# A change to a kernel

A Trainium2 kernel in Tile. Each change is traced through the code before it is run; then its result is given, and at the end why.

## The inputs

From the reference program:

~~~python
D_MODEL = 1024
BATCH = 1
SEQ = 1024
DEPTH = 2
GRID_W = 64
CTX_LEN = 256
HEAD_DIM = 64
SWA_HEADS = 6
SWA_KV_HEADS = 2
WINDOW = 128
GLB_HEADS = 6
GLB_KV_HEADS = 2
MLA_HEADS = 4
MLA_NOPE_DIM = 64
MLA_ROPE_DIM = 32
MLA_V_DIM = 64
MLA_Q_RANK = 256
MLA_KV_RANK = 128
MIX_WIDTH = (SWA_HEADS + GLB_HEADS) * HEAD_DIM + MLA_HEADS * MLA_V_DIM
BLOCK = 128
ROPE_THETA = 10000.0
N_EXPERTS = 16
N_GROUPS = 4
EXPERTS_PER_GROUP = N_EXPERTS // N_GROUPS
TOPK_GROUPS = 1
GROUP_SCORE_TOPK = 2
TOP_K = 2
D_EXPERT = 512
D_SHARED = 512
MOE_BLOCK = 128
EPS = 1e-6
NEG_INF = -1e30
IN_SPLIT_SIZES = (SWA_HEADS * HEAD_DIM, SWA_KV_HEADS * HEAD_DIM, SWA_KV_HEADS * HEAD_DIM,
                  GLB_HEADS * HEAD_DIM, GLB_KV_HEADS * HEAD_DIM, GLB_KV_HEADS * HEAD_DIM,
                  MLA_Q_RANK, MLA_KV_RANK, MLA_ROPE_DIM)
IN_WIDTH = sum(IN_SPLIT_SIZES)
IN_SPLIT_POINTS = tuple(int(p) for p in np.cumsum(IN_SPLIT_SIZES)[:-1])
_drawn_inputs = setup_inputs
def setup_inputs(seed: int = 0) -> dict:
    key = jax.random.key(seed)
    ks = jax.random.split(key, 26)
    L, D, E = DEPTH, D_MODEL, N_EXPERTS
    def nrm(k, shape, s):
        return jax.random.normal(k, shape, jnp.float32) * s
    return {
        "x": nrm(ks[0], (BATCH, SEQ, D), 1.0),
        "c": nrm(ks[1], (BATCH, D), 1.0),
        "ctx": nrm(ks[2], (BATCH, CTX_LEN, D), 1.0),
        "c_ctx": nrm(ks[3], (D,), 1.0),
        "w_mod": nrm(ks[4], (L, D, 6 * D), 0.5 * D ** -0.5),
        "b_mod": nrm(ks[5], (L, 6 * D), 0.02),
        "norm_mix_g": 1.0 + nrm(ks[6], (L, D), 0.1),
        "norm_ffn_g": 1.0 + nrm(ks[7], (L, D), 0.1),
        "w_in": nrm(ks[8], (L, D, IN_WIDTH), D ** -0.5),
        "w_out": nrm(ks[9], (L, MIX_WIDTH, D), MIX_WIDTH ** -0.5),
        "swa_sink": nrm(ks[10], (L, SWA_HEADS), 0.5),
        "glb_q_gain": 1.0 + nrm(ks[11], (L, HEAD_DIM), 0.1),
        "glb_k_gain": 1.0 + nrm(ks[12], (L, HEAD_DIM), 0.1),
        "mla_q_gain": 1.0 + nrm(ks[13], (L, MLA_Q_RANK), 0.1),
        "mla_w_uq": nrm(ks[14], (L, MLA_Q_RANK, MLA_HEADS * (MLA_NOPE_DIM + MLA_ROPE_DIM)), MLA_Q_RANK ** -0.5),
        "mla_kv_gain": 1.0 + nrm(ks[15], (L, MLA_KV_RANK), 0.1),
        "mla_w_ukv": nrm(ks[16], (L, MLA_KV_RANK, MLA_HEADS * (MLA_NOPE_DIM + MLA_V_DIM)), MLA_KV_RANK ** -0.5),
        "router_w": nrm(ks[17], (D, E), D ** -0.5),
        "router_bias": nrm(ks[18], (E,), 0.01),
        "exp_w_gate": nrm(ks[19], (L, E, D, D_EXPERT), D ** -0.5),
        "exp_w_up": nrm(ks[20], (L, E, D, D_EXPERT), D ** -0.5),
        "exp_w_down": nrm(ks[21], (L, E, D_EXPERT, D), D_EXPERT ** -0.5),
        "shr_w_gate": nrm(ks[22], (L, D, D_SHARED), D ** -0.5),
        "shr_w_up": nrm(ks[23], (L, D, D_SHARED), D ** -0.5),
        "shr_w_down": nrm(ks[24], (L, D_SHARED, D), D_SHARED ** -0.5),
        "final_norm_g": 1.0 + nrm(ks[25], (D,), 0.1),
    }
def setup_inputs(seed=0):
    import zlib
    import numpy as np
    out = dict(_drawn_inputs(seed))
    spreads = {}
    factors = {'swa_sink': 8.0, 'glb_q_gain': 5.028, 'glb_k_gain': 6.778, 'mla_q_gain': 4.125}
    for name, (base, spread) in spreads.items():
        noise = np.random.default_rng([zlib.crc32(name.encode()), seed]).standard_normal(out[name].shape)
        drawn = base * np.exp(spread * noise) if base else spread * noise
        out[name] = __import__('jax').numpy.asarray(drawn.astype(out[name].dtype))
    for name, factor in factors.items():
        out[name] = (out[name] * factor).astype(out[name].dtype)
    return out
~~~

## The kernel

This version passes the check below. Parts that the changes do not touch are left out, as marked.

~~~python
import heapq
from contextlib import ExitStack
import numpy as np
import concourse.bass as bass
import concourse.tile as tile
from concourse import mybir
F32 = mybir.dt.float32
F32R = mybir.dt.float32r
BF16 = mybir.dt.bfloat16
I32 = mybir.dt.int32
AF = mybir.ActivationFunctionType
OP = mybir.AluOpType
AX = mybir.AxisListType
ET = mybir.EngineType
PSUM = bass.MemoryType.PSUM
DRAM = bass.MemoryType.DRAM
P = 128
D = 1024
KD = D // P
DEPTH = 2
NB = 10
NCB = 2
T = NB * P
CTX = NCB * P
E = 16
CAP = 256
OVF = 18
NSLOT = E * CAP + OVF * P
# ... lines 29 to 37 left out
WO_LOAD = 100.0
WO_POOL = (2, 3)
WOUT = {"start": 25.0, "block": 11.6, "load": 14.0, "y": 8.0, "trans": 6.0}
# ... lines 41 to 43 left out
CELLS = 36
RAWS = 8
OV = [(*x, u) for x in [("gu", i) for i in range(4)] + [("d", i) for i in range(2)] for u in range(2)]
# ... lines 47 to 91 left out
class Plan:
    def __init__(self, room):
        self.room, self.ops, self.taken = dict(room), [], dict.fromkeys(room, 0)
    def add(self, eng, dur, run, at, after=(), take=(), give=()):
        o = dict(eng=eng, dur=dur, run=run, at=at, after=list(after), take=take, give=list(give), then=[], has={})
        for t, n in take:
            o["has"][t] = range(self.taken[t], self.taken[t] + n)
            self.taken[t] += n
        self.ops.append(o)
        return o
    def order(self):
        room, ready, events, seq, now, order = self.room, {}, [], 0, 0.0, []
        live = {t: [] for t in room}
# ... lines 105 to 116 left out
        while len(order) < len(self.ops) or events:
# ... lines 118 to 138 left out
            while events and events[0][0] <= now + 1e-9:
                _, _, what, i = heapq.heappop(events)
# ... lines 141 to 156 left out
class Net:
    def __init__(self, tc, I, out, dbg=None):
        self.tc, self.nc, self.I, self.out, self.dbg = tc, tc.nc, I, out, dbg or {}
        self.es = ExitStack()
    def pool(self, es, name, bufs=1, space=None, **kw):
# ... lines 162 to 165 left out
        return es.enter_context(self.tc.tile_pool(name=name, bufs=bufs, **kw))
    def t(self, pool, tag, shape, dt=F32, bufs=None):
        kw = {} if bufs is None else {"bufs": bufs}
        return pool.tile(list(shape), dt, name=tag, tag=tag, **kw)
    def split(self, hi, lo, src):
        self.nc.scalar.copy(hi, src)
        self.nc.vector.tensor_tensor(lo, src, hi.bitcast(F32), op=OP.subtract)
    def mm3(self, ps, ah, al, bh, bl, start, stop):
        mm = self.nc.tensor.matmul
        mm(ps, ah, bh, start=start, stop=False)
        mm(ps, ah, bl, start=False, stop=False)
        mm(ps, al, bh, start=False, stop=stop)
# ... lines 178 to 184 left out
    def const(self, pool, first, last, q=None):
# ... lines 186 to 192 left out
    def setup(self):
        nc, I = self.nc, self.I
# ... lines 195 to 233 left out
        self.h2 = d("h2", [T + P, D])
        self.S = []
        for l in range(DEPTH):
            self.S.append(dict(
# ... lines 238 to 240 left out
                h2=self.h2, f=d(f"f{l}", [T + P, D]), tok=d(f"tok{l}", [NSLOT, 2], F32)))
    def mod_steps(self, pool, ps, l, c0, wtile, q):
        nc, I = self.nc, self.I
        W = MW
        st = {}
        def load(z):
            w = st[z] = wtile()
            nc.sync.dma_start(w[:], I["w_mod"][l, z * 512:(z + 1) * 512, c0:c0 + W].rearrange("(k p) n -> p k n", p=P))
        def first():
# ... lines 250 to 270 left out
    def first_mods(self, pool, hp, ps, st, w_load, w_split):
        nc, I = self.nc, self.I
# ... lines 273 to 276 left out
        todo = [(seg, i * W) for seg in (1, 0) for i in range(n)]
# ... lines 278 to 282 left out
        ld = []
        def load():
            if len(ld) == len(todo):
                w_load()
                return w_load()
            seg, at = todo[len(ld)]
            c0 = seg * D + at
            w = self.t(pool, "wmod", [P, KD, W], bufs=3)
            src = I["w_mod"][0, :, c0:c0 + W].rearrange("(k p) n -> p k n", p=P)
            nc.sync.dma_start(w[:, 0:4], src[:, 0:4])
            nc.sync.dma_start(w[:, 4:8], src[:, 4:8])
            ld.append(w)
        def first(i):
# ... lines 296 to 304 left out
        for i, (seg, at) in enumerate(todo):
# ... lines 306 to 327 left out
    def mrow(self, pool, tag, l, seg, s, bufs=1):
# ... lines 329 to 347 left out
    def gather(self, pool, l, b, bufs=1, q=None):
        S, q = self.S[l], q or self.nc.sync
# ... lines 350 to 356 left out
    def prefetch(self, l):
        nc = self.nc
        pool = self.pool(self.pre_es, "pre", side="right")
        last = l == DEPTH - 1
        rows = {"gate": self.mod[l][5][0 if last else 1, :]}
        if last:
            rows["fg"] = self.I["final_norm_g"]
        else:
            rows["A"], rows["B"] = (self.mod[l + 1][seg][1, :] for seg in (1, 0))
        for b in (NCB, NCB + 1) if last else (0,):
            t = self.pre[b] = self.t(pool, f"x{b}", [P, D])
            nc.sync.dma_start(t[:], self.S[l]["x"][b])
        for n, r in rows.items():
            t = self.pre[n] = self.t(pool, n, [P, D])
            nc.sync.dma_start(t[:], r.partition_broadcast(P))
# ... lines 372 to 387 left out
    def projections(self, l, es):
        nc, I, tc = self.nc, self.I, self.tc
        S = self.S[l]
        pp = self.pool(es, "qkvp", space=PSUM)
        PSB = {"tp": 2, "qkv": 4, "aux": 2}
        ps = lambda s, tag, shape: s.t(pp, tag, shape, bufs=PSB[tag])
        wp = self.pool(es, "qkvw")
        rp = self.pool(es, "qkvr")
        hp = self.pool(es, "qkvh")
        psm = lambda tag: self.t(pp, {"m1": "tp", "m2": "aux"}[tag], [P, 512], bufs=2)
        st = {}
        wh, wl, raw, split = {}, {}, [], []
# ... lines 400 to 421 left out
        def w_split(n):
            while len(split) < min(n + 1, NW):
# ... lines 424 to 426 left out
                hi = self.t(wq if i else wp, f"wh{i}", [P, w], F32R)
                lo = slot((i - 1) % 9, F32R)
# ... lines 429 to 441 left out
        def fetch(b):
            lat = b >= NCB
            s = 0 if lat else 1
            if l and b == 0:
                st.update(self.pre)
            if b == NCB:
                if l:
                    st["gate"] = self.mrow(hp, "gate", l - 1, 5, s)
                st["A"] = self.mrow(hp, "A", l, 1, s)
                st["B"] = self.mrow(hp, "B", l, 0, s)
            if l == 0:
                x = self.t(hp, "x", [P, D], bufs=1)
                src = I["x"][0, (b - NCB) * P:(b - NCB + 1) * P] if lat else I["ctx"][0, b * P:(b + 1) * P]
                nc.scalar.dma_start(x[:], src)
                return x, st["A"], st["B"]
            return (*self.gather(hp, l - 1, b, q=nc.scalar if b == 1 else nc.sync), st["gate"], st["A"], st["B"])
        first = fetch(0)
# ... lines 459 to 468 left out
        def fronts(b, f):
# ... lines 470 to 474 left out
            def two():
# ... lines 476 to 483 left out
            hT = [None, None]
# ... lines 485 to 492 left out
        def product(b, g, hT, half, pt=None):
# ... lines 494 to 510 left out
        def ahead(n):
            while done["load"] < min(n, 2 * nmods):
                mods[done["load"] // 2][0](done["load"] % 2)
                done["load"] += 1
        def mod_slot():
            i = done["first"]
            if i > nmods or not nmods:
                return
            ahead(2 * i + 3)
# ... lines 520 to 523 left out
            ahead(2 * i + 5)
            done["first"] += 1
        with tc.manual_schedule(engines={ET.PE, ET.Activation, ET.DVE, ET.Pool}):
            hT, fr = fronts(0, first)
            for i, f in enumerate(fr):
                f()
                w_split(i - 1)
            nxt = nxt or fetch(1)
            old = new = None
            for b in range(NB + 1):
                old, new = new, self.block_qkv(hp, ps, l, b, mla_w, gq, gm) if b < NB else None
                if b + 1 < NB:
                    hT2, fr = fronts(b + 1, nxt)
                for i in range(8):
                    g, half = divmod(i, 2)
                    if b == 0:
                        w_split(i + 3)
                    if new:
                        if half:
                            product(b, g, hT, 1, pt)
                        else:
                            pt = product(b, g, hT, 0)
                    if b and not half:
                        mod_slot()
                    if i >= 6 and b + 1 < NB:
# ... lines 549 to 552 left out
                    if new and half:
                        new["ev"][g](pt)
                    if i in (0, 2, 4) and b + 1 < NB:
# ... lines 556 to 558 left out
                if b + 1 < NB:
                    hT = hT2
                if b + 2 < NB:
                    nxt = fetch(b + 2)
            while nmods and done["first"] <= nmods:
                mod_slot()
    def block_qkv(self, hp, ps, l, b, mla_w, gq, gm):
        nc, S = self.nc, self.S[l]
        lat = b >= NCB
        kv_only = l == DEPTH - 1 and not lat
        j = b - NCB
# ... lines 570 to 575 left out
        lo = 256 if kv_only else 0
        k0 = lo // P
# ... lines 578 to 655 left out
        def latT():
            lt = d["lt"]
            t = d["latT"] = self.t(hp, "sT", [P, 2, 4, P], F32R, bufs=2)
            tp = ps(self, "aux", [P, 4, P])
# ... lines 660 to 662 left out
        def mla():
# ... lines 664 to 666 left out
            if not kv_only:
                MQ = d["MQ"] = self.t(hp, "MQ", [P, 4, 96], bufs=1)
                pq = ps(self, "aux", [P, 512])
# ... lines 670 to 672 left out
            pk = ps(self, "aux", [P, 512])
# ... lines 674 to 688 left out
        def spill(dst, n, r, srcs):
            HT = self.t(hp, "sT", [P, 2, 4, P], F32R, bufs=2)[0:r]
            tp = ps(self, "aux", [P, 4, P])
            for a, src in enumerate(srcs):
# ... lines 693 to 709 left out
    def attention(self, l, yT, kq, w, wo_load, wo_split):
        nc, I = self.nc, self.I
        es = ExitStack()
        with es:
# ... lines 714 to 720 left out
            self.half, self.turn = self.t(pp, "c", [P, 2, CTX], bufs=1), 0
            plan = Plan(BUFS)
            with self.tc.manual_schedule(engines={ET.PE, ET.Activation, ET.DVE, ET.Pool}):
                at, y = self.ctx_plan(plan, ap, pp, l, yT, sk) if l < DEPTH - 1 else (0.0, {})
                at, wo = self.latent_plan(plan, ap, pp, l, yT, sk, at, y, wo_load, wo_split)
                self.wout_plan(plan, ap, pp, l, yT, w, at, y, wo)
                plan.run()
                b0 = 0 if l < DEPTH - 1 else NCB
                nc.scalar.activation(self.sc[:, b0:NB], self.sc[:, b0:NB], AF.Sigmoid)
            if b0:
                nc.vector.memset(self.sc[:, 0:b0], 0.5)
    def latent_plan(self, plan, ap, pp, l, yT, sk, at, y, wo_load, wo_split):
# ... lines 733 to 736 left out
        def load(h, at):
            new = h % 3 == 0 or h >= 12
            L[h] = {}
            kq = lambda: self.load_head(l, h, L, l and h == heads[0])
            v = lambda: self.load_values(ap, l, h, L)
            kq = plan.add("DMA", 2.0 if not new else 5.0 if h < 12 else 5.5, kq, at, loads[heads[heads.index(h) - 1]] if h != heads[0] else [],
                          [("Q", 1)] + ([("K", 1)] if new else []))
            v = plan.add("DMA", 1.8 if new else 0.0, v, at, [kq], [("V", 1)] if new else [])
            loads[h] = kq, v
            users[h] = {"K": [], "V": []}
        load(heads[0], at)
        for n, h in enumerate(heads):
            scores, prods = [], []
            if n < 15:
                load(heads[n + 1], at)
            for r in ((2, 6), (6, 10)):
                u = span(h)
                Pd, norms = {}, {}
                for i, qb in enumerate(range(*r)):
                    q = self.softmax(ap, pp, l, h, qb, L, Pd, sk)
                    t = at + i * u / 4
                    s = [plan.add("PE", d, f, t + j * PRI["step"], loads[h][0:1], [(q["bank"][j], 1)] + ([] if j else [("st", 1)]))
                         for j, (d, f) in enumerate(q["score"])]
                    m = []
                    for j, (d, f) in enumerate(q["max"]):
                        m.append(plan.add("DVE", d, f, t + j * PRI["step"] + PRI["max"], [s[j]] + (m[-1:] if h < 6 else []),
                                          [("sm", 1)] if h < 6 and j == 0 else [], [(q["bank"][j], 1)] if h < 6 else []))
                    if q["top"]:
                        m = [plan.add("DVE", 0.07, q["top"], t + PRI["max"], m)]
                    e = []
                    for j, (d, f) in enumerate(q["exp"]):
                        e.append(plan.add("Activation", d, f, t + PRI["exp"] + j * PRI["step"], m + e[-1:],
                                          [] if j else [("P", 1)], [("sm" if h < 6 else q["bank"][j], 1)]))
                    if q["sum"]:
                        e = [plan.add("DVE", 0.07, q["sum"], t + PRI["norm"], e)]
# ... lines 772 to 777 stand in the diff
                for b in range(*r):
                    y.setdefault(b, []).append(out)
            k0 = h - h % 3 if h < 12 else h
            users[k0]["K"] += scores
            users[k0]["V"] += prods
            plan.add(None, 0.0, None, 0.0, scores, [], [("Q", 1)])
            if h >= 12 or h % 3 == 2:
                for x in "KV":
# ... lines 786 to 792 stand in the diff
                t = at + PRI["lag"] + 2 * k + j
                a = plan.add("Activation", 0.9, hi, t, [ld] + wo, [] if j else [("KQ"[k % 2], 1)])
                e, d = ("Pool", 2.4) if k in WO_POOL else ("DVE", 1.14)
                wo = [plan.add(e, d, lo, t, [a] + wo)]
            parts.append(wo[0])
        if l == 0:
            for i, t in enumerate((self.h2, self.S[0]["f"], self.S[1]["f"])):
# ... lines 800 to 806 stand in the diff
        L = {}
        for g in range(3):
            heads = range(6 * g, min(6 * g + 6, 16))
            def load(g=g):
                L[g] = self.load_ctx(ap, l, g)
            ld = plan.add("DMA", 6.0, load, at - 10.0, ends[-1:], [("K", 1), ("Q", 1), ("V", 1)])
            ends.append(ld)
            scores, prods = [], []
            for h in heads:
                q = self.ctx_head(ap, pp, yT, h, L, g, sk, py)
                s = plan.add("PE", 0.65 if g == 2 else 0.43, q["score"], at, [ld], [("s", 1), ("st", 1)])
                m = plan.add("DVE", 0.85 if g == 0 else 0.6, q["max"], at + 0.6, [s])
                e = plan.add("Activation", 1.0, q["exp"], at + PRI["exp"], [m], [("P", 1)], [("s", 1)])
                v = plan.add("DVE", 0.3 if g == 0 else 0.1, q["inv"], at + 4.0, [e])
                n = plan.add("Pool", 0.95, q["norm"], at + 4.0, [v], [], [("st", 1)])
                t = plan.add("PE", 0.43, q["trans"], at + 6.0, [n], [("tp", 1)], [("P", 1)])
                a = plan.add("Activation", 0.48, q["hi"], at + 6.5, [t], [("pt", 1)])
                b = plan.add("DVE", 0.6, q["lo"], at + 7.0, [a], [], [("tp", 1)])
                p = plan.add("PE", 0.43, q["prod"], at + 8.0, [b] + prods[-1:], [] if h % 2 else [("py", 1)], [("pt", 1)])
                scores.append(s)
                prods.append(p)
                if h % 2:
                    z = [plan.add("Activation", 0.48, q["out"][0], at + 9.0, [p], [("yt", 1)])]
                    z.append(plan.add("DVE", 0.6, q["out"][1], at + 9.0, [p] + z, [], [("py", 1)]))
                    y.append(plan.add("Pool", 1.3, q["out"][2], at + 10.0, z, [], [("yt", 1)]))
# ... lines 832 to 834 left out
        return at, {b: y[:] for b in range(NCB)}
    def load_head(self, l, h, L, first=False):
        nc, S = self.nc, self.S[l]
        dma = nc.sync.dma_start
        cut = (0, 7 * P, T) if first else (0, T)
        a0 = CTX if l == DEPTH - 1 else 0
        new = h % 3 == 0 or h >= 12
        K = L[h]["K"] = self.t(self.kq, "K", [P, 2, T], F32R, bufs=BUFS["K"]) if new else L[h - 1]["K"]
        Q = L[h]["Q"] = self.t(self.kq, "Q", [P, 2, T], F32R, bufs=BUFS["Q"])
# ... lines 844 to 858 left out
    def load_values(self, ap, l, h, L):
# ... lines 860 to 862 left out
        V = L[h]["V"] = self.t(ap, "V", [P, NB, P], F32R, bufs=BUFS["V"])
        self.nc.sync.dma_start(V[:].bitcast(F32), self.S[l]["v"][h // 3 if h < 12 else h - 8])
    def load_ctx(self, ap, l, g, q=None):
        nc, S = self.nc, self.S[l]
        dma = (q or nc.sync).dma_start
        flat = lambda t: t[:].rearrange("p a b -> p (a b)")
        K = flat(self.t(self.kq, "K", [P, 2, T], F32R, bufs=2))
        Q = flat(self.t(self.kq, "Q", [P, 2, T], F32R, bufs=2))
        V = flat(self.t(ap, "V", [P, NB, P], F32R, bufs=2))
        t = slice(0, CTX)
        if g < 2:
            nk = 2
            K = K[:, 0:4 * CTX].rearrange("p (v z t) -> p v z t", v=2, z=2)
            Q = Q[:, 0:6 * CTX].rearrange("p (h t) -> p h t", t=CTX)
# ... lines 877 to 883 left out
        else:
            nk = 4
            K = K[:, 0:8 * CTX].rearrange("p (v z t) -> p v z t", v=4, z=2)
            Q = Q[:, 0:8 * CTX].rearrange("p (v z t) -> p v z t", v=4, z=2)
# ... lines 888 to 890 left out
        V = V[:, 0:nk * CTX].rearrange("p (v b d) -> p v b d", v=nk, b=NCB)
        dma(V.bitcast(F32), S["v"][2 * g:2 * g + nk, :, 0:NCB].rearrange("v p b d -> p v b d"))
        return K, Q, V
    def ctx_head(self, ap, pp, yT, h, L, g, sk, py):
# ... lines 895 to 898 left out
        def score():
            K, Q, _ = L[g]
            mm = nc.tensor.matmul
            d["l"] = self.t(pp, "s", [P, 512], bufs=BUFS["s"])[:].rearrange("p (b k) -> p b k", b=NCB)
            for b in range(NCB):
# ... lines 904 to 914 left out
        def exp():
            st = d["st"]
            p = d["p"] = self.t(ap, "P", [P, T], bufs=BUFS["P"])[:, 0:2 * CTX].rearrange("p (b k) -> p b k", b=NCB)
            for b in range(NCB):
# ... lines 919 to 927 left out
        def norm():
            p = d["p"]
            nc.gpsimd.tensor_tensor(p, p, d["st"][:, 6:8, None].to_broadcast([P, NCB, CTX]), op=OP.mult)
        def trans():
            tp = d["tp"] = self.t(pp, "tp", [P, 4, P], bufs=BUFS["tp"])
            for kb in range(NCB):
                for b in range(NCB):
                    nc.tensor.transpose(tp[:, NCB * kb + b], d["p"][:, b, kb * P:kb * P + P], self.ident)
        def hi():
            d["pt"] = self.t(ap, "pt", [P, 2, 4, P], F32R, bufs=BUFS["pt"])
            nc.scalar.copy(d["pt"][:, 0], d["tp"][:])
        def lo():
            nc.vector.tensor_tensor(d["pt"][:, 1], d["tp"][:], d["pt"][:, 0].bitcast(F32), op=OP.subtract)
        z = h % 2
        def prod():
# ... lines 943 to 945 left out
            for kb in range(NCB):
                for i in range(2):
                    nc.tensor.matmul(o, L[g][2][:, u, kb], d["pt"][:, i, NCB * kb:NCB * kb + NCB],
# ... lines 949 to 954 left out
        def add():
            for a in range(2):
                c = slice(a * CTX, (a + 1) * CTX)
                nc.gpsimd.tensor_tensor(yT[64 * a:64 * a + 64, h // 2, 0:CTX], d["yt"][:, 0, c], d["yt"][:, 1, c], op=OP.add)
        return {"score": score, "max": top, "exp": exp, "inv": inv, "norm": norm, "trans": trans, "hi": hi, "lo": lo,
                "prod": prod, "out": (out0, out1, add)}
    def softmax(self, ap, pp, l, h, qb, L, Pd, sk):
# ... lines 962 to 965 left out
        if swa:
            k0, k1 = P * max(NCB, qb - 1), P * min(NB, qb + 2)
# ... lines 968 to 974 left out
        def product(dst, a, b):
            K, Q = L[h]["K"], L[h]["Q"]
# ... lines 977 to 982 left out
        def score(i):
# ... lines 984 to 988 left out
            else:
                s = self.half[:, self.turn, 0:b - a]
# ... lines 991 to 996 left out
        def top(i):
# ... lines 998 to 1006 left out
            cut = [a, CTX, b] if qb == NCB and a < CTX else [a, b]
            for x, y in zip(cut, cut[1:]):
                m = x + P if qb == NCB and x >= CTX else x
# ... lines 1010 to 1039 left out
        step = lambda f, ds: [(x, lambda i=i: f(i)) for i, x in enumerate(ds)]
        return {"score": step(score, [0.44 if swa and x > 256 else mm(x) for x in n]),
                "max": step(top, [dve(x) + 0.1 * (swa and qb == NCB) for x in n]), "top": None if swa else top_all,
                "exp": step(exp, [act(w)] if swa else [act(x) for x in n]),
                "bank": ["s" if x > CTX else "c" for x in n], "sum": None if swa else total, "inv": inv, "norm": (0.07 + 0.00173 * w, norm)}
    def pv_plan(self, plan, ap, pp, yT, h, r, L, load, Pd, norms, at, span):
# ... lines 1046 to 1048 left out
        tiles = []
        for kb in range(NB):
            a, b = (max(q0, kb - 1), min(q1, kb + 2)) if h < 6 and kb >= NCB else (q0, q1)
# ... lines 1052 to 1055 left out
        def trans(i):
            kb, a, b = tiles[i]
            tp = st["tp", i] = self.t(pp, "tp", [P, 4, P], bufs=BUFS["tp"])
            for qb in range(a, b):
                p, k0 = Pd[qb]
                c = kb * P if kb < NCB else CTX + kb * P - k0
                nc.tensor.transpose(tp[:, qb - a], p[:, c:c + P], self.ident)
        def hi(i):
# ... lines 1064 to 1066 left out
        def lo(i):
# ... lines 1068 to 1074 left out
            nc.tensor.matmul(st["py"][:, (a - q0) * P:(b - q0) * P], L[h]["V"][:, kb], st[i][:, z, 0:b - a],
                             start=(i == z == 0), stop=stop)
# ... lines 1077 to 1081 left out
        def add():
            z = 64 * (h % 2)
            yt = st["yt"]
            nc.gpsimd.tensor_tensor(yT[z:z + 64, h // 2, q0 * P:q1 * P], yt[:, 0, 0:w], yt[:, 1, 0:w], op=OP.add)
# ... lines 1086 to 1101 left out
    def wout_load(self, l, pool, kq):
        raw = [self.t(pool, f"wo{i}", [P, D]) for i in range(KD)]
        w = []
        hi = {}
        def load(k):
            for i in (2 * k, 2 * k + 1):
                self.nc.scalar.dma_start(raw[i][:], self.I["w_out"][l, i * P:(i + 1) * P])
        def split(k, j):
# ... lines 1110 to 1116 left out
            def low():
                h, lo = w[i]
# ... lines 1119 to 1122 left out
    def wout_plan(self, plan, ap, pp, l, yT, w, at, y, wo):
        nc, I, S = self.nc, self.I, self.S[l]
        mm = nc.tensor.matmul
        rows, row_ops = {}, {}
        def row(n, seg, s, at, tag, after=()):
            def load():
                if tag == "V":
                    t = self.t(ap, "V", [P, NB, P], F32R, bufs=BUFS["V"])[:].rearrange("p a b -> p (a b)").bitcast(F32)
                elif tag == "yt":
                    t = self.t(ap, "yt", [P, 2, 512], bufs=BUFS["yt"])[:].rearrange("p a b -> p (a b)")
                elif tag == "P":
                    t = self.t(ap, "P", [P, T], bufs=BUFS["P"])[:]
                else:
                    t = self.t(self.wop, tag, [P, D])[:]
                rows[n, s] = t[:, 0:D]
                nc.sync.dma_start(rows[n, s], self.mod[l][seg][s, :].partition_broadcast(P))
# ... lines 1139 to 1152 left out
    def wout_block(self, plan, ap, pp, l, yT, w, b, at, y, wo, rows, row_ops, late):
        nc, I, S = self.nc, self.I, self.S[l]
# ... lines 1155 to 1158 left out
        def load():
            d["x"] = tp()
            if l == 0:
                src = I["x"][0, (b - NCB) * P:(b - NCB + 1) * P] if b >= NCB else I["ctx"][0, b * P:(b + 1) * P]
            else:
                src = S["x"][b]
            nc.sync.dma_start(d["x"], src)
# ... lines 1166 to 1170 left out
        def product(n, kp):
# ... lines 1172 to 1174 left out
            for k in (2 * kp, 2 * kp + 1):
                hi, lo = (x[:, n * 512:(n + 1) * 512] for x in w[k])
# ... lines 1177 to 1180 left out
        def add(n):
            x = d["x"][:, n * 512:(n + 1) * 512]
            nc.gpsimd.tensor_tensor(x, x, d["g", n], op=OP.add)
# ... lines 1184 to 1202 left out
        def hi(g):
            d["hT", g] = self.t(ap, "pt", [P, 2, 4, P], F32R, bufs=BUFS["pt"])
            nc.scalar.copy(d["hT", g][:, 0], d["tp", g][:])
        def lo(g):
            nc.vector.tensor_tensor(d["hT", g][:, 1], d["tp", g][:], d["hT", g][:, 0].bitcast(F32), op=OP.subtract)
# ... lines 1208 to 1225 left out
        ld = plan.add("DMA", 2.0, load, at - WOUT["load"], [], [("P", 1)])
        yh = plan.add("Activation", 0.9, yhi, at - WOUT["y"], y, [("P", 2)])
        yl = plan.add("DVE", 1.14, ylo, at - WOUT["y"], [yh])
        mms, adds = [yl], []
        for n in range(2):
            for kp in range(KD // 2):
                mms = [plan.add("PE", 1.3, lambda n=n, kp=kp: product(n, kp), at + 5 * n + 1.3 * kp, mms + [wo[kp]],
                                [] if kp else [("s", 1)])]
            g = plan.add("DVE", 0.6, lambda n=n: gated(n), at + 5.2 * (n + 1), mms + [row_ops["gate", s]], [("sm", 1)], [("s", 1)])
            adds.append(plan.add("Pool", 1.15, lambda n=n: add(n), at + 5.2 * (n + 1), [g, ld], [], [("sm", g)]))
        plan.add(None, 0.0, None, 0.0, mms, [], [("P", yh)])
        if b == NCB - 1:
# ... lines 1238 to 1240 left out
        def rest(nxt):
            t = at + 11.0
            sx = plan.add("Pool", 1.04, store, t + 2.5, adds)
            sq = plan.add("Activation", 1.05, square, t, adds, [("P", 1), ("st", 1)])
            r = plan.add("DVE", 0.07, mean, t, [sq])
            r = plan.add("Pool", 0.46, root, t, [r])
            nm = plan.add("DVE", 2.5, norm, t + 1.0, [r, row_ops["A", s], row_ops["B", s]], [], [("st", sq)])
            plan.add(None, 2.0, None, 0.0, [nm, sx], [], [("P", ld)])
            sh = plan.add("Pool", 1.04, store_h, t + 4.0, [nm])
            los, tr = [], []
            for g in range(2):
                tr.append(plan.add("PE", 0.44, lambda g=g: trans(g), t + WOUT["trans"] + g, [nm], [("tp", 1)]))
                x = plan.add("Activation", 0.48, lambda g=g: hi(g), t + WOUT["trans"] + g, tr[-1:], [("pt", 1)])
                los.append(plan.add("DVE", 0.6, lambda g=g: lo(g), t + WOUT["trans"] + g, [x], [], [("tp", 1)]))
            plan.add(None, 2.0, None, 0.0, tr + [sh], [], [("P", sq)])
            t += WOUT["trans"] + 4.0
            rt = plan.add("PE", 0.9, router, t, los, [("c", 1)], [("pt", 2)])
            c = plan.add("Activation", 0.16, logits1, t, [rt], [("sm", 1)])
            x = plan.add("PE", 0.06, logits2, t, [c], [], [("sm", c)])
            x = plan.add("Activation", 0.08, logits3, t, [x], [("st", 1)])
            plan.add("DVE", 0.1, logits4, t, [x], [], [("c", 1), ("st", x)])
        return rest
    def route(self, l, rt, ps):
        nc = self.nc
        S = self.S[l]
        V, G = nc.vector, nc.gpsimd
        b0 = NCB if l == DEPTH - 1 else 0
        nb = NB - b0
        self.const(rt, "tok", "none")
        c = self.c
        sc = self.sc[:, b0:NB]
# ... lines 1272 to 1313 left out
        for j in range(2):
            V.tensor_copy(tw[:, :, j, 0], c["tok"][:, b0:NB])
# ... lines 1316 to 1319 left out
        p1 = ps(self, "tp", [P, nb, E])
        nc.tensor.matmul(p1[:], self.trib[:], A[:], start=True, stop=True)
        p2 = ps(self, "tp", [P, nb, E])
# ... lines 1323 to 1340 left out
        for i, s in enumerate((1, 2, 4, 8)):
# ... lines 1342 to 1374 left out
        slot = self.t(rt, "slot", [P, nb, 2], I32)
# ... lines 1376 to 1387 left out
        pt = ps(self, "tp", [P, 4, P])
        for j in range(2):
            nc.tensor.transpose(pt[:, j, 0:nt], zr[:, :, j], self.ident[0:nt, 0:nt])
        self.gidx = self.t(self.rtp, "gidx", [P, nt + 1], I32)
        V.memset(self.gidx[:, nt:], 0)
        V.tensor_copy(self.gidx[:, 0:nt], pt[:, 0, 0:nt])
# ... lines 1394 to 1396 left out
    def cell(self, wp, n, dt=F32R):
        return self.t(wp, f"c{n}", [P, 1024], dt)
    def load_half(self, w, kind, i, u, src):
        if kind == "gu":
# ... lines 1401 to 1404 left out
    def gu_mm(self, g, hT, w, kps=range(4)):
        for kp in kps:
            for m in range(2):
                for k2 in range(2):
                    k = 2 * kp + k2
                    c = slice(k2 * 512, (k2 + 1) * 512)
                    hi, lo = w[kp][m]
                    self.mm3(g[m][:], hT[:, 0, k], hT[:, 1, k], hi[:, c], lo[:, c], k == 0, k == KD - 1)
    def d_mm(self, o, aT, w, ns=range(2)):
        for n in ns:
            for k in range(4):
                c = slice(k % 2 * 512, (k % 2 + 1) * 512)
                hi, lo = w[n][k // 2]
                self.mm3(o[n][:], aT[:, 0, k], aT[:, 1, k], hi[:, c], lo[:, c], k == 0, k == 3)
    def act(self, hp, g):
        a = self.t(hp, "a", [P, 512], bufs=2)
        self.nc.scalar.activation(a[:], g[0][:], AF.Silu)
        self.nc.vector.tensor_tensor(a[:], g[1][:], a[:], op=OP.mult)
        return a
    def actT(self, hp, ps, a):
        tp = ps(self, "tp", [P, 4, P])
        for k in range(4):
            self.nc.tensor.transpose(tp[:, k], a[:, k * P:(k + 1) * P], self.ident)
        aT = self.t(hp, "aT", [P, 2, 4, P], F32R, bufs=2)
        self.split(aT[:, 0], aT[:, 1], tp[:])
        return aT
    def y_out(self, hp, l, o, idx, w):
# ... lines 1432 to 1434 left out
        self.nc.gpsimd.indirect_dma_start(
            out=self.S[l]["f"][:, :], out_offset=bass.IndirectOffsetOnAxis(ap=idx, axis=0),
            in_=y[:], in_offset=None, compute_op=OP.add)
    def moe(self, l):
        nc, I, tc = self.nc, self.I, self.tc
        S = self.S[l]
        last = l == DEPTH - 1
        b0 = NCB if last else 0
        es = ExitStack()
        with es:
            pp = self.pool(es, "moep", space=PSUM)
            wp = self.pool(es, "moew")
            hp = self.pool(es, "moeh")
            PSB = {"tp": 2, "g": 2, "u": 2, "o": 2}
            ps = lambda s, tag, shape: s.t(pp, tag, shape, bufs=PSB[tag])
            two = lambda: (ps(self, "g", [P, 512]), ps(self, "u", [P, 512]))
            outp = lambda: (ps(self, "o", [P, 512]), ps(self, "o", [P, 512]))
            def fetch(src=None, idx=None, hr=None):
                hr = hr or self.t(hp, "hr", [P, D], bufs=2)
                if idx is None:
                    nc.sync.dma_start(hr[:], src)
                else:
                    nc.gpsimd.indirect_dma_start(out=hr[:], out_offset=None, in_=S["h2"][:, :],
                                                 in_offset=bass.IndirectOffsetOnAxis(ap=idx, axis=0))
                return hr
            def hidden(hr):
                hT = self.t(hp, "hT", [P, 2, KD, P], F32R, bufs=2)
                def half(g):
                    tp = ps(self, "tp", [P, 4, P])
                    for j in range(4):
                        k = 4 * g + j
                        nc.tensor.transpose(tp[:, j], hr[:, k * P:(k + 1) * P], self.ident)
                    self.split(hT[:, 0, 4 * g:4 * g + 4], hT[:, 1, 4 * g:4 * g + 4], tp[:])
                return hT, half
            def both(hr):
                hT, half = hidden(hr)
                half(0)
                half(1)
# ... lines 1473 to 1490 stand in the diff
                    self.load_half(raws[-1][2], kind, i, u, shr if e < 0 else srcs[e])
            def piece(n=1):
                for _ in range(n):
                    if raws and len(free) > 1:
                        x, c, r = raws.pop(0)
                        held[x] = [free.pop(0), free.pop(0)]
                        hi, lo = W[x] = [self.cell(wp, m) for m in held[x]]
                        self.split(hi[:], lo[:], r[:])
                        free.append(c)
                    top_up()
            def release(kind, e, n):
                for i in range(n):
                    for u in range(2):
                        free.extend(held[kind, e, i, u])
                top_up()
            gus = lambda e: [[W["gu", e, i, u] for u in range(2)] for i in range(4)]
            ds_ = lambda e: [[W["d", e, i, u] for u in range(2)] for i in range(2)]
            rt_es = ExitStack()
            rt = self.pool(rt_es, "route")
            sh = {}
            def sh_out(b, o, n):
                c = slice(n * 512, n * 512 + 512)
                if n == 0:
                    sh[0] = self.t(hp, "y", [P, D], bufs=2)
                    nc.scalar.copy(sh[0][:, c], o[n][:])
                else:
                    nc.vector.tensor_copy(sh[0][:, c], o[n][:])
# ... lines 1518 to 1582 stand in the diff
            for t in o:
                nc.tensor.matmul(t[:], lhs, rhs, start=True, stop=True)
        hT = {(0, i): both(hr[i]) for i in range(2)}
        piece(8)
        a, vals = {}, {}
        for e in range(E + 1):
            more = e + 1 < E
            if e < E:
                vals[e] = nc.values_load(self.flag[0:1, e:e + 1], engines=[ET.PE], min_val=0, max_val=1,
                                         skip_runtime_bounds_check_because="a comparison's result")
            if more:
                hr = [fetch(idx=self.gidx[:, 2 * e + 2 + i:2 * e + 3 + i]) for i in range(2)]
            if e < E:
                w = gus(e)
                g = two()
                self.gu_mm(g, hT[e, 0], w, [0])
                piece(2)
                self.gu_mm(g, hT[e, 0], w, [1])
            aT = []
            if e:
                aT.append(self.actT(hp, ps, a[e - 1, 0]))
            piece(2)
            if e < E:
                self.gu_mm(g, hT[e, 0], w, [2])
            if e:
                aT.append(self.actT(hp, ps, a[e - 1, 1]))
            piece(2)
            if e < E:
                self.gu_mm(g, hT[e, 0], w, [3])
                a[e, 0] = self.act(hp, g)
                g = two()
                for arm in tc.Switch({ET.PE: vals[e]}, 2):
                    if arm:
                        self.gu_mm(g, hT[e, 1], w)
                    else:
                        skip(g, hT[e, 1][:, 0, 0], w[0][0][0][:, 0:512])
# ... lines 1619 to 1625 stand in the diff
            piece(1)
            if e:
                d = ds_(e - 1)
                o = outp()
                self.d_mm(o, aT[0], d, [0])
            if more:
                half(1)
            piece(1)
            if e:
                self.d_mm(o, aT[0], d, [1])
                self.y_out(hp, l, o, *self.rows(2 * e - 2))
                piece(1)
            if more:
                hT[e + 1, 1], half = hidden(hr[1])
                half(0)
            piece(1)
            if e:
                o = outp()
                for arm in tc.Switch({ET.PE: vals[e - 1]}, 2):
                    if arm:
                        self.d_mm(o, aT[1], d)
                    else:
                        skip(o, aT[1][:, 0, 0], d[0][0][0][:, 0:512])
            if more:
                half(1)
            if e:
# ... lines 1652 to 1658 stand in the diff
        nc, I = self.nc, self.I
        ds = bass.ds
        e = nc.values_load(self.oei[0:1, ds(i, 1)], engines=[ET.SP], min_val=0, max_val=E - 1,
                           skip_runtime_bounds_check_because="clamped")
        src = tuple(I[n][l, ds(e, 1)].rearrange("o k n -> (o k) n") for n in ("exp_w_gate", "exp_w_up", "exp_w_down"))
        return lambda k: self.load_half(raw[k], *OV[k], src)
    def overflow(self, l, hp, wp, i, raw, cells, hr, fetch, both, two, outp, ps):
        nc = self.nc
        ds = bass.ds
        hT = both(hr)
        gw = self.t(hp, "ovw", [P, 1], bufs=1)
        nc.vector.tensor_copy(gw[:], self.gw[:, ds(i + 2 * E, 1)])
        ge = self.t(hp, "ovg", [P, 2], I32, bufs=1)
        nc.vector.tensor_copy(ge[:], self.gidx[:, ds(i + 2 * E, 2)])
        fetch(idx=ge[:, 1:2], hr=hr)
# ... lines 1674 to 1686 stand in the diff
            self.d_mm(o, aT, half("d", j), [j])
        self.y_out(hp, l, o, ge[:, 0:1], gw[:])
    def final(self):
        nc, I = self.nc, self.I
        es = ExitStack()
        with es:
            fp = self.pool(es, "fin")
            gate, fg = self.pre["gate"], self.pre["fg"]
            for b in range(NCB, NB):
                x, y = self.gather(fp, DEPTH - 1, b, 4)
                nc.gpsimd.tensor_tensor(y[:], y[:], gate[:], op=OP.mult)
                nc.vector.tensor_tensor(x[:], x[:], y[:], op=OP.add)
                o = self.t(fp, "o", [P, D], bufs=2)
                ss = self.t(fp, "ss", [P, 1], bufs=2)
                nc.scalar.activation(o[:], x[:], AF.Square, accum_out=ss[:])
                r = self.rinv(fp, ss[:], D)
                nc.vector.scalar_tensor_tensor(o[:], x[:], r[:], fg[:], op0=OP.mult, op1=OP.mult)
                nc.scalar.dma_start(self.out[0, (b - NCB) * P:(b - NCB + 1) * P, :], o[:])
# ... lines 1705 to 1737 left out
def kernel(**inputs):
# ... lines 1739 to 1741 left out
    arrays, I = {}, {}
    for name in _INS + ["consts"]:
        a = host_consts() if name == "consts" else np.ascontiguousarray(inputs[name])
        arrays[f"in_{name}_dram"] = a
        I[name] = nc.dram_tensor(f"in_{name}_dram", a.shape, mybir.dt.from_np(a.dtype), kind="ExternalInput").ap()
    out = nc.dram_tensor("out_0_dram", (1, 1024, D), F32, kind="ExternalOutput").ap()
# ... lines 1748 to 1751 left out
~~~

## The check

Each version is built for the chip and then run in the instruction-level simulator with its race detector on. The run must end, and the outputs must be finite and agree with the reference within bounds. A version can fail by a data race, a semaphore race, a deadlock, NaN or inf, wrong values, a read of memory that it has not written, or a refusal by the build. The simulator fills memory that was never written with NaN and refuses most reads of bytes that still belong to an earlier tile. Tile gives a tile its slot at its first write; tiles of one tag take their slots in the order in which the code first writes them, while other ready work may be reordered; a deadlock over slots is found when the kernel is built. The race detector takes semaphore waits and drains, with what follows from them, as order. Queue order serves between TensorE's matmuls and transposes, except in the row-tile case below; on another engine it does not order a compute instruction's write after an earlier compute instruction's read, whatever the distance. It also counts as data races, when nothing orders them, two engines on one PSUM bank and 32-partition quadrant, reads included; two matmuls from different row tiles of one tiling mode into one bank and quadrant; and two Pool instructions in which different Q7 cores both read or both write the same 16 partitions, the cores being counted from each operand's start partition. A wait on an engine's compute instruction covers its earlier compute instructions. Most reads of SBUF or PSUM bytes last written under another tensor's name are refused, padding included.

## Change 1, to the kernel above

~~~diff
--- before.py
+++ after.py
@@ -772,6 +772,8 @@
                     v = plan.add("DVE", 0.07, q["inv"], t + PRI["norm"], e)
                     norms[qb] = plan.add("Pool", *q["norm"], t + PRI["norm"], [v], [], [("st", 1)])
                     scores += s
+                if n == 9:
+                    mid = s[0]
                 at += u
                 p, out = self.pv_plan(plan, ap, pp, yT, h, r, L, loads[h][1], Pd, norms, at + PRI["lag"] * u / 4, u)
                 prods.append(p)
@@ -786,7 +788,7 @@
                     plan.add(None, 0.0, None, 0.0, users[k0][x], [], [(x, 1)])
         wo, parts = [], []
         for k in range(4):
-            ld = plan.add("Activation", 0.1, lambda k=k: wo_load(k), at - WO_LOAD)
+            ld = plan.add("Activation", 0.1, lambda k=k: wo_load(k), at - WO_LOAD, [mid])
             ld = plan.add(None, 10.0, None, 0.0, [ld])
             for j in range(2):
                 hi, lo = wo_split(k, j)
@@ -800,7 +802,7 @@
                 plan.add("Activation", 0.1, lambda t=t: nc.scalar.dma_start(
                     t[T:T + P, :].rearrange("p (a d) -> p a d", d=CTX),
                     self.c["mask"][:, 0:CTX].rearrange("p (o d) -> p o d", o=1).to_broadcast([P, D // CTX, CTX])),
-                    at - WO_LOAD + 10 * i)
+                    at - WO_LOAD + 10 * i, [mid])
         return at, parts
     def ctx_plan(self, plan, ap, pp, l, yT, sk):
         at, ends, py, y = 0.0, [], {}, []
@@ -1473,18 +1475,18 @@
                 return hT
             shr = (I["shr_w_gate"][l], I["shr_w_up"][l], I["shr_w_down"][l])
             srcs = [(I["exp_w_gate"][l, e], I["exp_w_up"][l, e], I["exp_w_down"][l, e]) for e in range(E)]
-            order = [("gu", -1, i) for i in range(4)] + [("d", -1, i) for i in range(2)]
-            order += [("gu", 0, i) for i in range(4)]
+            order = [("gu", 0, i) for i in range(4)]
             for e in range(1, E + 1):
                 if e < E:
                     order += [("gu", e, i) for i in range(4)]
                 order += [("d", e - 1, i) for i in range(2)]
             W = {}
-            todo = [(*x, u) for x in order for u in range(2)]
+            halves = lambda order: [(*x, u) for x in order for u in range(2)]
+            todo = halves([("gu", -1, i) for i in range(4)] + [("d", -1, i) for i in range(2)])
             free = [*range(10, 20), *range(10), *range(20, CELLS)]
             raws, held = [], {}
-            def top_up():
-                while todo and len(raws) < RAWS and len(free) > 2:
+            def top_up(keep=2):
+                while todo and len(raws) < RAWS and len(free) > keep:
                     kind, e, i, u = x = todo.pop(0)
                     n = free.pop(0)
                     raws.append((x, n, self.cell(wp, n, F32)))
@@ -1518,65 +1520,64 @@
                     nc.sync.dma_start(S["f"][b * P:(b + 1) * P, :], sh[0][:])
             with tc.manual_schedule(engines={ET.PE, ET.Activation, ET.DVE, ET.Pool}):
                 routing = self.route(l, rt, ps)
-                blocks = list(range(b0, NB))
-                hr = {b0: fetch(S["h2"][b0 * P:(b0 + 1) * P, :])}
+                blocks = [*range(NCB, NB), *range(b0, NCB)]
+                n = len(blocks)
+                fetch_h = lambda i: fetch(S["h2"][blocks[i] * P:(blocks[i] + 1) * P, :])
+                hr = fetch_h(0)
                 top_up()
                 piece(4)
-                hT = {b0: both(hr[b0])}
+                hT = both(hr)
                 piece(4)
-                a = {}
-                for b in blocks + [NB]:
-                    if b < NB:
-                        if b + 1 < NB:
-                            hr[b + 1] = fetch(S["h2"][(b + 1) * P:(b + 2) * P, :])
+                for i in range(n + 1):
+                    if i + 1 < n:
+                        hr = fetch_h(i + 1)
+                    if i < n:
                         g = two()
-                        self.gu_mm(g, hT[b], gus(-1), range(0, 2))
-                    if b == b0:
+                        self.gu_mm(g, hT, gus(-1), range(0, 2))
+                    if i == 0:
                         piece(4)
-                    if b > b0:
-                        aT = self.actT(hp, ps, a[b - 1])
-                    if b < NB:
-                        self.gu_mm(g, hT[b], gus(-1), range(2, 4))
-                        a[b] = self.act(hp, g)
-                        if b > b0 and b < b0 + 4:
-                            piece(2)
-                        if b == NB - 1:
-                            release("gu", -1, 4)
-                            piece(4)
-                    if b + 1 < NB:
-                        hT[b + 1], half = hidden(hr[b + 1])
+                    if i > 0:
+                        aT = self.actT(hp, ps, a)
+                    if i < n:
+                        self.gu_mm(g, hT, gus(-1), range(2, 4))
+                        a = self.act(hp, g)
+                    if i == 2:
+                        raw = [self.cell(wp, free.pop(0), F32) for _ in OV]
+                        load = self.ov_load(l, raw, 0)
+                        for k in range(len(OV)):
+                            load(k)
+                    if i == n - 1:
+                        release("gu", -1, 4)
+                        parts = [free.pop(0) for _ in range(8)]
+                        ov_hr = fetch(idx=self.gidx[:, 2 * E:2 * E + 1], hr=self.cell(wp, free.pop(0), F32))
+                        hr = [fetch(idx=self.gidx[:, i:i + 1]) for i in range(2)]
+                        todo += halves(order)
+                        top_up(0)
+                    if i + 1 < n:
+                        hT, half = hidden(hr)
                         half(0)
-                    if b > b0:
+                    if i > 0:
                         o = outp()
                         self.d_mm(o, aT, ds_(-1), [0])
-                        sh_out(b - 1, o, 0)
-                    if b + 1 < NB:
+                        sh_out(blocks[i - 1], o, 0)
+                    if i + 1 < n:
                         half(1)
-                    if b > b0:
+                    if i > 0:
                         self.d_mm(o, aT, ds_(-1), [1])
-                        sh_out(b - 1, o, 1)
-                    if b == NB:
-                        release("d", -1, 2)
-                    if b in (b0, b0 + 1, NB - 2):
+                        sh_out(blocks[i - 1], o, 1)
+                    if i in (0, 1, n - 2):
                         next(routing)
-                    if b == NB - 1:
-                        hr = [fetch(idx=self.gidx[:, i:i + 1]) for i in range(2)]
+                release("d", -1, 2)
+                parts += [c for x in held if x[0] == "d" for c in held[x]]
                 rt_es.close()
-                def ahead():
-                    cells = [free.pop(0) for _ in OV]
-                    raw = [self.cell(wp, c, F32) for c in cells]
-                    load = self.ov_load(l, raw, 0)
-                    for k in range(len(OV)):
-                        load(k)
-                    hr = fetch(idx=self.gidx[:, 2 * E:2 * E + 1])
-                    self.prefetch(l)
-                    return raw, [c for c in range(CELLS) if c not in cells], hr
-                first = self.routed(l, hp, ps, two, outp, fetch, hidden, both, hr, piece, release, ahead, gus, ds_)
             nov = nc.values_load(self.flag[0:1, E:E + 1], min_val=0, max_val=OVF,
                                  skip_runtime_bounds_check_because="bounded by the number of assignments")
             with tc.For_i(0, nov, 1) as i:
-                self.overflow(l, hp, wp, i, *first, fetch, both, two, outp, ps)
-    def routed(self, l, hp, ps, two, outp, fetch, hidden, both, hr, piece, release, ahead, gus, ds_):
+                self.overflow(l, hp, wp, i, raw, parts, ov_hr, fetch, both, two, outp, ps)
+            with tc.manual_schedule(engines={ET.PE, ET.Activation, ET.DVE, ET.Pool}):
+                free.extend(c for c in range(CELLS) if c not in free + [n for _, n, _ in raws])
+                self.routed(l, hp, ps, two, outp, fetch, hidden, both, hr, piece, release, gus, ds_)
+    def routed(self, l, hp, ps, two, outp, fetch, hidden, both, hr, piece, release, gus, ds_):
         nc, tc = self.nc, self.tc
         S = self.S[l]
         def skip(o, lhs, rhs):
@@ -1619,7 +1620,7 @@
                 release("gu", e, 4)
                 a[e, 1] = self.act(hp, g)
             if e == E - 1:
-                first = ahead()
+                self.prefetch(l)
             if more:
                 hT[e + 1, 0], half = hidden(hr[0])
                 half(0)
@@ -1652,7 +1653,6 @@
                 release("d", e - 1, 2)
                 self.y_out(hp, l, o, *self.rows(2 * e - 1))
             piece(4)
-        return first
     def rows(self, i):
         return self.gidx[:, i:i + 1], self.gw[:, i:i + 1]
     def ov_load(self, l, raw, i):
@@ -1674,13 +1674,19 @@
         load = self.ov_load(l, raw, i + 1)
         g = two()
         w = {}
-        for n, x in enumerate(OV):
-            w[x] = hi, lo = [self.cell(wp, c) for c in cells[2 * n:2 * n + 2]]
+        half = lambda kind, j: {j: [w[kind, j, u] for u in range(2)]}
+        def parts(n):
+            c = 2 * (n % 8)
+            w[OV[n]] = hi, lo = [self.cell(wp, c) for c in cells[c:c + 2]]
             self.split(hi[:], lo[:], raw[n][:])
             load(n)
-        half = lambda kind, j: {j: [w[kind, j, u] for u in range(2)]}
+        for n in range(8):
+            parts(n)
         for j in range(4):
             self.gu_mm(g, hT, half("gu", j), [j])
+            if j < 2:
+                parts(8 + 2 * j)
+                parts(9 + 2 * j)
         aT = self.actT(hp, ps, self.act(hp, g))
         o = outp()
         for j in range(2):
~~~

### Trace

1. The hunks in order.
   - `latent_plan`: keeps `mid = s[0]` at `n == 9`. The `wo_load` ops and the layer-0 mask DMAs on the Activation queue now come after `mid`.
   - `moe` lists: the shared expert's halves are the only initial `todo`; routed halves move to `order`. `top_up` takes `keep`.
   - Shared loop: the blocks are reordered. At `i == 2` twelve `raw` cells are taken. At `i == n - 1` eight `parts` cells, one `ov_hr` cell and `top_up(0)` follow. After the loop come `release("d", -1, 2)` and `parts += ...`.
   - The `For_i` overflow loop now precedes `routed`, and `free.extend` runs between them.
   - `routed`: `ahead` becomes `self.prefetch(l)`, and no `first` is returned.
   - `overflow`: the split cells are 16, reused through `2 * (n % 8)`. Tags touched include `c0` to `c35`, `hr`, `hT`, `y`.

2. Does `mid` close a cycle in the plan? `mid` is a PE score op of the tenth head. Its printed inputs are the head load and room in the score bank and `st`. The added edges run from it to Activation load ops, whose users are the `wo` splits and `wout_plan`, which follow the latent heads. No printed score op depends on `wo`. `n` reaches 9, since loads run while `n < 15`, so the name is bound. The mask DMAs write rows `T:T + P` of tables; an added predecessor takes no order away. No fault here.

3. The cell list, first trips. `free` is 10..19, 0..9, 20..35, 36 cells in all. `todo` has (4 + 2) * 2 = 12 halves. The first `top_up()` takes eight raws: 10..17. `free` has 28.
   `piece(4)`: pairs (18,19), (1,2), (4,5), (7,8) are held; 10..13 are returned; 0, 3, 6, 9 become raws. `todo` is empty and `free` has 20.
   The second `piece(4)`: pairs (20,21), (22,23), (24,25), (26,27) are held and 14..17 returned. `free` has 16. These eight pieces are the eight `gu` halves.

4. At `i == 0`, `piece(4)` handles the four `d` halves: pairs (28,29), (30,31), (32,33), (34,35). Cells 0, 3, 6, 9 are returned. `raws` is empty, 24 cells are held, and `free` is 10..17, 0, 3, 6, 9, exactly 12. At `i == 2`, `len(OV)` is 6 * 2 = 12, so `raw` takes all twelve and `free` is empty. The pops cannot underflow.

5. The last block, `i == n - 1` (9 in layer 0, 7 in layer 1). `release("gu", -1, 4)` extends `free` by 18, 19, 1, 2, 4, 5, 7, 8, 20..27. Its `top_up()` does nothing, because `todo` is still empty. `parts` takes 18, 19, 1, 2, 4, 5, 7, 8 and `ov_hr` takes 20. Seven cells remain: 21..27. After `todo += halves(order)`, `top_up(0)` loads seven routed halves into them. Now `len(raws)` is 7, one below `RAWS = 8`, and `free` is empty.

6. After the loop, what does `release("d", -1, 2)` do? It extends `free` by 28..35 and then calls `top_up()`, whose `keep` is 2. The test `while todo and len(raws) < RAWS and len(free) > keep` is true: routed halves remain, 7 < 8 and 8 > 2. It pops 28 and executes `raws.append((x, n, self.cell(wp, n, F32)))`, then `load_half`, a load into that cell. `raws` becomes 8 and `free` is 29..35.

7. Which cells go into `parts` next? `parts += [c for x in held if x[0] == "d" for c in held[x]]` reads `held`, not `free`. `held` has only the shared expert's `d` entries at this point, and `release` does not remove them. The addition is 28, 29, ..., 35. So `parts` has 16 cells and index 8 is cell 28, which step 6 gave to an unread raw load. The two lists overlap in one cell.

8. Does the overflow body write cell 28? `parts(n)` uses `c = 2 * (n % 8)`. At `n = 0` it takes indices 0 and 1, cells 18 and 19. At `n = 4` it takes indices 8 and 9, cells 28 and 29. At `n = 7` it takes 34 and 35; at `n = 8` it wraps to 18 and 19. Thus `self.cell(wp, 28)` makes a new tile of tag `c28`, first written by `self.split` inside `For_i`.

9. Can the old `c28` tile be released before that write? `cell` gives no `bufs`, and `moew` is opened by `self.pool(es, "moew")` with default `bufs=1`, so the tag has one slot. The old tile is the eighth routed raw, expert 0's `gu` half (3, 1). Its reader is `self.split(hi[:], lo[:], r[:])` in `piece`, and the first `piece` after the release is `piece(8)` in `routed`, behind the loop. A tile's release waits for all its accessors. The loop's write needs the slot, the slot needs the split, and the split is placed after the loop. A runtime `nov` of zero does not help, because the body is scheduled when built.

10. Is this dissolved by the later bookkeeping? `free.extend(c for c in range(CELLS) if c not in free + [n for _, n, _ in raws])` adds 0..20 and leaves 21..28 to the raws. It treats 28 as live for `piece`, so the later read is real. The other seven raws, 21..27, are outside `parts` and can cross the loop.

11. Remaining places. The wrap at `n = 8` reuses `c18` after `gu_mm` for `j = 0`, which reads `OV` 0 and 1; `parts(8)` and `parts(9)` replace only those. At `j = 1`, `parts(10)` and `parts(11)` replace `OV` 2 and 3 after their reads. Those reuses are ordered. `ov_hr` in cell 20 is not in `parts` and is last read before `routed` can take 20. The two `hr` tiles with `bufs=2` cross the loop, but overflow's `fetch` passes `hr=hr` and makes no new one.

12. The cycle over the single `c28` slot follows from fixed counts and holds in both layers. It is met at build time, before any race or value could be seen. The forecast is a slot deadlock.

Verdict before the run: it deadlocks (chance of passing: 4 in 100).

### Result

The version deadlocked.

~~~text
DeadlockException: Deadlock detected!
Tile c10_12724 (needed by I-12725, InstDMACopy from kernel.py::1406) is waiting for a slot of tag 'c10' (without tag= or offset=, a tile's tag is its name) of pool 'moew' (bufs=1); all of that tag's slots are held by c10_11572.
Tile c13_12730 (needed by I-12731, InstDMACopy from kernel.py::1406) is waiting for a slot of tag 'c13' (without tag= or offset=, a tile's tag is its name) of pool 'moew' (bufs=1); all of that tag's slots are held by c13_11575.
Tile c16_12736 (needed by I-12737, InstDMACopy from kernel.py::1406) is waiting for a slot of tag 'c16' (without tag= or offset=, a tile's tag is its name) of pool 'moew' (bufs=1); all of that tag's slots are held by c16_11578.
Tile hr_12741 (needed by I-12744, InstDMACopy from kernel.py::1459) is waiting for a slot of tag 'hr' (without tag= or offset=, a tile's tag is its name) of pool 'moeh' (bufs=2); all of that tag's slots are held by hr_12367, hr_12371.
Tile c22_12773 (needed by I-12774, InstDMACopy from kernel.py::1406) is waiting for a slot of tag 'c22' (without tag= or offset=, a tile's tag is its name) of pool 'moew' (bufs=1); all of that tag's slots are held by c22_12377.
Tile c25_12791 (needed by I-12792, InstDMACopy from kernel.py::1406) is waiting for a slot of tag 'c25' (without tag= or offset=, a tile's tag is its name) of pool 'moew' (bufs=1); all of that tag's slots are held by c25_12383.
Tile c28_12527 (needed by I-12468, BassTileLoopBlock from kernel.py::1575) is waiting for a slot of tag 'c28' (without tag= or offset=, a tile's tag is its name) of pool 'moew' (bufs=1); all of that tag's slots are held by c28_12457.
If the tiles on a line above must be live at the same time, raise bufs= for their tag or give some of them another tag.
  line 1754, in kernel: with tile.TileContext(nc) as tc:
~~~

## Trying a fix

Steps 6 to 9 found this: `c28_12527`, which loop block I-12468 needs, waits on `c28_12457`, the raw load behind `release("d", -1, 2)`. The other lines wait behind it. The repair must keep cells 28 to 35 out of `free` until `free.extend`.

~~~diff
--- before.py
+++ after.py
@@ -1568,5 +1568,4 @@
                     if i in (0, 1, n - 2):
                         next(routing)
-                release("d", -1, 2)
                 parts += [c for x in held if x[0] == "d" for c in held[x]]
                 rt_es.close()
~~~

Cells 28 to 35 pass straight from the shared weights to `parts`; only raws 21 to 27 cross the loop. `free.extend` then adds 29 cells beside seven raws, and after the first `piece` the counts are 26 free and eight raws, as in the failing version, so routed bookkeeping should not underflow. The remaining risk is a race or slot fault that the deadlock hid, chiefly around the moved loop; a pass is more likely than not. Chance of passing: 80 in 100.

The patched version passed the check.

The run confirms that the deadlock is gone; the patched version was not run on a chip. The patch cures the fault and gives up the eighth routed load's start before the loop. "must keep cells 28 to 35 out of `free`" is too strong: a release without the refill would also do. "only raws 21 to 27 cross the loop" holds among the cells with routed loads; the two `hr` tiles cross it too. The counts of 26 free and eight raws are those after the first trip of `piece(8)`; after the whole call 12 cells are free beside eight raws.

## Why change 1 failed

The rule that decides the case is that a one-slot tag takes a new tile only after the last use of the old one; it comes from the message, with the cell lists in the code. Before the change the overflow loop followed `routed`, whose `piece` calls read the raw loads, so a refill inside `release` was read ahead of the loop.

On a chip. The build stops while the instructions are being ordered, so no program exists and nothing reaches a chip.

The trace in hindsight. The forecast was right, by the true cause. Steps 6 to 9 decided it and hold: the refill takes a cell that `held` still hands to the loop, and its reader stands behind the loop. In step 7, `held` also still has the shared expert's `gu` entries, which the test `x[0] == "d"` leaves out; the 16 cells stand. Step 2 rests partly on left-out lines of `wout_load` and `pv_plan`; the message names no plan op, and the patched version keeps the `mid` edges. Step 11's wrap of `2 * (n % 8)` also stands unchanged in the patched version. No second fault showed.

To carry over. When a loop is moved ahead of work whose loads are already started, and both draw on one-slot tags from a hand-kept free list, list the cells in which the loop makes new tiles and those of earlier tiles still used after it, including any refill hidden in a release helper; unless those later uses can be reordered ahead of the loop, the two lists must be disjoint.
